# A change to a kernel

A Trainium2 kernel in raw Bass. Each change is traced through the code before it is run; then its result is given, and at the end why.

## The inputs

From the reference program:

~~~python
D_MODEL = 1024
BATCH = 1
SEQ = 256
DEPTH = 1
DEC_BATCH = 1
DEC_SEQ = 1024
PAST_LEN = 512
GRID_W = 64
D_A = D_MODEL
A_GROUPS = 4
A_CHUNK = 128
D_B = D_MODEL
POOL_WINDOWS = (2, 4, 8, 16)
B_GROUPS = len(POOL_WINDOWS)
B_GW = D_B // B_GROUPS
RET_HEADS = 4
RET_DV = D_MODEL // RET_HEADS
RET_DK = RET_DV // 2
RET_CHUNK = 128
PEER_HEADS = 8
PEER_NKEYS = 128
PEER_EXPERTS = PEER_NKEYS * PEER_NKEYS
PEER_DKEY = 256
PEER_TOPK = 16
PEER_BLOCK = 128
N_BRANCH = 3
EPS = 1e-6
IN_SPLITS = (D_A, D_A, D_B, RET_HEADS * RET_DK, RET_HEADS * RET_DK, RET_HEADS * RET_DV,
             RET_HEADS * RET_DV, RET_HEADS * RET_DV, N_BRANCH * D_MODEL)
IN_COLS = sum(IN_SPLITS)
IN_OFFSETS = tuple(int(o) for o in np.cumsum(IN_SPLITS)[:-1])
kernel_name = 'hybrid_gmlp_pool_retention_peer_flow_step'
_drawn_inputs = setup_inputs
def setup_inputs(seed: int = 0) -> dict:
    key = jax.random.key(seed)
    ks = jax.random.split(key, 21)
    f32 = jnp.float32
    nrm = lambda k, shape, s: jax.random.normal(k, shape, f32) * s
    base_logit = jnp.log(2.0 ** (5.0 + jnp.arange(RET_HEADS, dtype=f32)) - 1.0)
    return {
        'x_prompt': nrm(ks[0], (BATCH, SEQ, D_MODEL), 1.0),
        'x_sample': nrm(ks[1], (DEC_BATCH, DEC_SEQ, D_MODEL), 1.0),
        'state_ret': nrm(ks[2], (DEC_BATCH, DEPTH, 2, RET_HEADS, RET_DK, RET_DV), 1.0),
        'c': nrm(ks[3], (DEC_BATCH, D_MODEL), 1.0),
        'c_ctx': nrm(ks[4], (D_MODEL,), 1.0),
        'w_mod': nrm(ks[5], (DEPTH, D_MODEL, 6 * D_MODEL), 0.5 * D_MODEL ** -0.5),
        'b_mod': nrm(ks[6], (DEPTH, 6 * D_MODEL), 0.01),
        'norm_g': 1.0 + nrm(ks[7], (DEPTH, 2, D_MODEL), 0.02),
        'w_in': nrm(ks[8], (DEPTH, D_MODEL, IN_COLS), D_MODEL ** -0.5),
        'w_out': nrm(ks[9], (DEPTH, D_MODEL, D_MODEL), D_MODEL ** -0.5),
        'gmlp_ws': nrm(ks[10], (DEPTH, A_GROUPS, A_CHUNK, A_CHUNK), 0.5 * A_CHUNK ** -0.5),
        'gmlp_b': 1.0 + nrm(ks[11], (DEPTH, A_GROUPS, A_CHUNK), 0.02),
        'gmlp_ln_g': 1.0 + nrm(ks[12], (DEPTH, D_A), 0.02),
        'pool_w': nrm(ks[13], (DEPTH, B_GROUPS, B_GW, B_GW), B_GW ** -0.5),
        'pool_scale': 1.0 + nrm(ks[14], (DEPTH, D_B), 0.02),
        'ret_decay': base_logit[None, None, :] + nrm(ks[15], (DEPTH, 2, RET_HEADS), 0.1),
        'peer_wq': nrm(ks[16], (DEPTH, D_MODEL, PEER_HEADS * PEER_DKEY), D_MODEL ** -0.5),
        'peer_subkeys': nrm(ks[17], (DEPTH, PEER_HEADS, 2, PEER_NKEYS, PEER_DKEY // 2), (PEER_DKEY // 2) ** -0.5),
        'peer_u': nrm(ks[18], (DEPTH, PEER_EXPERTS, D_MODEL), D_MODEL ** -0.5),
        'peer_v': nrm(ks[19], (DEPTH, PEER_EXPERTS, D_MODEL), 0.5),
        'final_norm_g': 1.0 + nrm(ks[20], (D_MODEL,), 0.02),
    }
def setup_inputs(seed=0):
    import zlib
    import numpy as np
    out = dict(_drawn_inputs(seed))
    spreads = {}
    factors = {'gmlp_b': 200.0,
     'gmlp_ln_g': 200.0,
     'pool_scale': 140.678,
     'final_norm_g': 26.975,
     'state_ret': 23.272,
     'peer_wq': 5.366,
     'peer_subkeys': 5.408,
     'peer_u': 6.06,
     'peer_v': 5.387}
    for name, (base, spread) in spreads.items():
        noise = np.random.default_rng([zlib.crc32(name.encode()), seed]).standard_normal(out[name].shape)
        drawn = base * np.exp(spread * noise) if base else spread * noise
        out[name] = __import__('jax').numpy.asarray(drawn.astype(out[name].dtype))
    for name, factor in factors.items():
        out[name] = (out[name] * factor).astype(out[name].dtype)
    return out
~~~

## The kernel

This version passes the check below. Parts that the changes do not touch are left out, as marked.

~~~python
from contextlib import ExitStack
from dataclasses import dataclass
import numpy as np
import concourse.bass as bass
from concourse import mybir
ALU = mybir.AluOpType
ACT = mybir.ActivationFunctionType
AX = mybir.AxisListType
F32 = mybir.dt.float32
U32 = mybir.dt.uint32
P = 128
D = 1024
KD = D // P
CTX = 256
LAT = 1024
T = CTX + LAT
NC = T // P
CC = CTX // P
EPS = 1e-6
GRID_W = 64
WINDOWS = (2, 4, 8, 16)
G = len(WINDOWS)
GW = D // G
HEADS = 4
DK = 128
DV = 256
PH = 8
NK = 128
TOP = 16
# ... lines 30 to 35 stand in the diff
TMPS = 3
INS = 4
LHS = 8
KEEP = 6
ROWS = P
NR = NC * ROWS
ACT_LAG, PE_LAG = 1, 3
RANK_LAG = 3
LAST_PACE = 2.9
STAGES = ((0, 1), tuple(range(CC, NC)))
GROUPS = ((0, 1), (2, 3), (4, 5, 6), (7, 8, 9))
ORDER = tuple(c for cs in GROUPS for c in cs)
BASE = tuple(sum(len(cs) for cs in GROUPS[:k]) for k in range(len(GROUPS) + 1))
# ... lines 49 to 51 left out
    at = np.arange(n)
    return ((at[:, None] >= at[None, :] - a) & (at[:, None] <= at[None, :] + b)).astype(np.float64)
def pool_constants():
    rows = LAT // GRID_W
# ... lines 56 to 65 left out
def pool_sources(g, half):
    w = WINDOWS[g]
    a, b = w // 2, w - 1 - w // 2
    rows = LAT // GRID_W
    first, last = half * rows // 2 - a, (half + 1) * rows // 2 - 1 + b
    return range(max(first, 0) // 2, min(last, rows - 1) // 2 + 1)
def mirrored(G_, it, r):
    n = len(STAGES[G_])
    return it if r == 0 else n - 1 - it
# ... lines 75 to 85 stand in the diff
def gate_loads(p):
    return 1 + sum(of_latents(ORDER[n]) != of_latents(ORDER[n - 1]) for n in range(1, p + 1))
# ... lines 88 to 109 left out
class Plan:
    def __init__(self):
        self.front, self.units, self.last, self.at, self.ins = [], [], {}, {}, []
        self.tiles = self.norms = self.squares = self.gates = self.silus = 0
        self.scans = self.states = self.pools = 0
        self.ready, self.prepared, self.filler = {}, {}, iter(())
# ... lines 116 to 118 left out
    def add(self, kind, n=0, unit=None, unit_tiles=None, pe=0.0, act=0.0, dve=0.0, **kw):
        ev = Event(kind, n=n, t=self.tiles if n else -1, cost=(pe, act, dve), **kw)
        if unit is not None:
            if not self.units or self.units[-1] != unit:
                self.units.append(unit)
                ev.first = True
            ev.u = len(self.units) - 1
            self.last[ev.u] = self.tiles + (unit_tiles or n) - 1
        self.tiles += n
        self.front.append(ev)
        return ev
    def norm(self, ev):
        ev.q, self.norms = self.norms, self.norms + 1
    def square(self, ev):
        ev.s, self.squares = self.squares, self.squares + 1
    def gate(self, ev):
        ev.x, self.gates = self.gates, self.gates + 1
    def silu(self, ev):
        ev.y, self.silus = self.silus, self.silus + 1
    def takes(self, ev, what):
        ev.e = len(self.ins)
        self.ins.append(what)
    def hs(self, p):
        ev = self.add("hs", i=p, act=2.6, dve=2.6)
# ... lines 143 to 150 left out
    def fold(self, n):
        self.at["fold", n] = self.add("fold", 1, j=n, pe=1.2, dve=.2).t
    def stage(self, G_):
        cs = STAGES[G_]
# ... lines 155 to 193 left out
        for _ in self.filler:
            pass
        self.norm(self.add("on", g=G_, act=.2, dve=.4))
        step = 0
# ... lines 198 to 214 left out
    def fill(self):
        for _ in range(2):
# ... lines 217 to 219 left out
        ev = self.add("pw", n, g=G_, i=what[0], j=what[1], z=step, y=self.pools, pe=1.8 * n, dve=.7 * n)
        self.pools += n
        self.at["pw", G_, step] = ev.t + n - 1
    def group(self, k):
        cs = GROUPS[k]
# ... lines 225 to 230 left out
        ev = self.add("ln1", g=k, dve=.5)
# ... lines 232 to 295 left out
    def query(self, k, m):
        n, pairs = len(GROUPS[k]), 4 * len(GROUPS[k])
        tiles = (m < pairs) + (1 <= m <= pairs) + (2 <= m <= pairs + 1)
        ev = self.add("wq", tiles, ("wq", m // n, k) if m < pairs else None, unit_tiles=1, g=k, i=m,
                      pe=7.0 * (m < pairs) + 1.6 * (1 <= m <= pairs) + 1.0 * (m >= 2), act=1.2)
        if 2 <= m:
            self.at["rank", k, m - 2] = ev.t + tiles - 1
# ... lines 303 to 308 left out
    def ranking(self, k):
        cs = GROUPS[k]
        n, pairs = len(cs), 4 * len(cs)
        for m in range(RANK_LAG if k else 0):
            self.query(k, m)
            yield
        for m in range(pairs):
            if k and m + RANK_LAG < pairs + 2:
                self.query(k, m + RANK_LAG)
                yield
# ... lines 319 to 334 stand in the diff
            if p < 4:
                ev = self.add("mod", 1, ("wmod", p), j=p, pe=4.5, act=.6)
                self.at["mod", p] = ev.t
                if p:
                    self.fold(p - 1)
        self.fold(3)
# ... lines 341 to 351 left out
        for n, ev in enumerate(self.front):
# ... lines 353 to 355 left out
        start = {k: next(n for n, ev in enumerate(self.front) if ev.kind == "ln1" and ev.g == k)
                 for k in range(len(GROUPS))}
        for e, n in enumerate(takes):
            k = self.front[n].g
            at = start[k]
            if e >= INS:
                at = max(at, takes[e - INS])
# ... lines 363 to 369 stand in the diff
            total = sum(wall[a:b])
            rows = min(len(cs) * ROWS, total / LAST_PACE if k == len(GROUPS) - 1 else len(cs) * ROWS)
            spent = 0.0
            for n in range(a, b):
                spent += wall[n]
                due[n + 1] = BASE[k] * ROWS + rows * spent / total
        self.loaded, self.tail, self.x_at, self.gt_at, row = set(), [], 0, 0, 0
        for n, ev in enumerate(self.front):
# ... lines 378 to 387 left out
    def slot(self, R):
        return R % FEW if R < self.few else (FEW + R - self.few) % SLOTS
# ... lines 390 to 396 left out
    def row(self, R, n):
        self.events.append(Event("row", i=R))
        for ev in self.tail[:1]:
# ... lines 400 to 418 stand in the diff
        if p < NC and rows >= p * ROWS + 12:
            self.gt_at += 1
            if p == 0 or gate_loads(p) > gate_loads(p - 1):
                self.events.append(Event("ldg", p=p, c=ORDER[p]))
        p = self.x_at
        if p < NC and rows >= p * ROWS + 24:
            self.events.append(Event("ldx", p=p, c=ORDER[p]))
            self.x_at += 1
class Steps:
    def __init__(self, eng, sem):
        self.eng, self.sem, self.n = eng, sem, 0
    def step(self, ins):
        self.n += 1
        return ins.then_inc(self.sem, 1)
    def settle(self):
        if self.n:
            self.eng.wait_ge(self.sem, self.n)
    def link(self, ins):
        self.step(ins)
        self.settle()
def build(nc, a):
    plan = Plan()
    units, last, at, ins = plan.units, plan.last, plan.at, plan.ins
    with ExitStack() as ctx:
        def sb(name, shape, dt=F32):
            return ctx.enter_context(nc.sbuf_tensor(name, shape, dt))
# ... lines 445 to 466 left out
        S = view(12 * D, D, "p (r b d) -> p r b d", r=2, b=2)
# ... lines 468 to 487 left out
        inb = sb("inb", [P, INS, UW])
        junk = inb[:, 0:2, :].rearrange("p a n -> p (a n)")
# ... lines 490 to 504 stand in the diff
        cond = sb("cond", [P, KD * 2])
        sel = sb("sel", [P, 2])
# ... lines 507 to 526 left out
        mv = sb("mv", [P, 3, 2])
# ... lines 528 to 536 left out
        bp = sb("bp", [P, TOP], U32)
        ab = sb("ab", [P, 2, TOP], U32)
        abf = sb("abf", [P, 2, TOP])
        picked = sb("picked", [P, 2, TOP])
        iota16 = sb("iota16", [P, TOP])
        nmax = sb("nmax", [P, 2, 2])
# ... lines 543 to 548 stand in the diff
        hTd = nc.dram_tensor("hT_scratch", [NC, P, KD, P], F32, kind="Internal").ap()
        od = nc.dram_tensor("o_scratch", [NC, HEADS, P, 2, DV], F32, kind="Internal").ap()
        yd = nc.dram_tensor("pool_scratch", [NC, P, D], F32, kind="Internal").ap()
        x1d = nc.dram_tensor("x1_scratch", [NC, P, D], F32, kind="Internal").ap()
        h2d = nc.dram_tensor("h2_scratch", [NC, P, D], F32, kind="Internal").ap()
        m8d = nc.dram_tensor("mask_scratch", [HEADS, P, UW], F32, kind="Internal").ap()
        modd = nc.dram_tensor("mod_scratch", [8, D], F32, kind="Internal").ap()
# ... lines 556 to 562 stand in the diff
        full = [sem(f"full_{b}") for b in range(BANKS)]
        freed = [sem(f"freed_{b}") for b in range(BANKS)]
        unit_in = [sem(f"unit_in_{b}") for b in range(2)]
# ... lines 566 to 571 left out
        h2R_in = [sem(f"h2R_in_{b}") for b in range(2)]
        row_in = [sem(f"row_in_{b}") for b in range(SLOTS)]
        acc_free = [s["acc0_free"], s["acc1_free"]]
        def filled(eng, t):
            eng.wait_ge(full[t % BANKS], t // BANKS + 1)
        def emptied(eng, t):
            eng.wait_ge(freed[t % BANKS], t // BANKS + 1)
# ... lines 579 to 581 left out
            return 16 * sum(transfers(n) for n in range(u % 2, u + 1, 2))
        def before(G_, ctx_count, lat_count):
# ... lines 584 to 589 stand in the diff
        block = ctx.enter_context(nc.Block())
        @block.sync
        def _(sp):
            def load_unit(u):
# ... lines 594 to 608 left out
                else:
                    src = {"wmod": ("wmod", n), "head": ("whead", 2 * n), "head2": ("whead", 2 * n + 1),
# ... lines 611 to 621 left out
            for ev in plan.events:
# ... lines 623 to 677 left out
                elif k == "gin":
                    g = ev.g
                    cs = GROUPS[g]
# ... lines 681 to 701 left out
                elif k == "ln1":
                    g = ev.g
                    if g < 2:
                        G_ = FIRST[g]
# ... lines 706 to 724 left out
                for e in ev.loads:
# ... lines 726 to 728 left out
                    if what == "o":
                        src = od[c, n].rearrange("p r d -> p (r d)")
                    elif what == "yb":
                        src = yd[c][:, n * UW:(n + 1) * UW]
                    else:
                        src = a["x"][c][:, n * UW:(n + 1) * UW]
                    sp.dma_start(inb[:, e % INS, :], src).then_inc(in_in[e % INS], 16)
# ... lines 736 to 738 left out
        def _(pool):
# ... lines 740 to 754 left out
            st.step(g.iota(colf[:, 0:1], [[0, 1]], base=P - 1, channel_multiplier=-1,
                           allow_small_or_imprecise_dtypes=True))
            st.step(g.iota(colf[:, 1:2], [[0, 1]], base=0, channel_multiplier=1,
                           allow_small_or_imprecise_dtypes=True))
            st.step(g.iota(iota16[:, :], [[1, TOP]], base=0, channel_multiplier=0,
                           allow_small_or_imprecise_dtypes=True))
# ... lines 761 to 770 stand in the diff
            st.step(g.tensor_scalar(relf, relf, 0.0, None, ALU.max))
            st.step(g.tensor_scalar(relb, relb, 0.0, None, ALU.max))
            st.settle()
            pool.sem_inc(s["pool_consts"], 1)
            pool.wait_ge(s["exps_done"], 1)
            for h in range(HEADS):
                st.step(g.affine_select(out=m8[:, h, 0:P], in_=m8[:, h, 0:P], compare_op=ALU.is_ge,
                                        fill=0.0, base=0, pattern=[[1, P]], channel_multiplier=-1))
                st.step(g.affine_select(out=m8[:, h, P:2 * P], in_=m8[:, h, P:2 * P], compare_op=ALU.is_ge,
                                        fill=0.0, base=0, pattern=[[-1, P]], channel_multiplier=1))
# ... lines 781 to 793 stand in the diff
                    out=slot(R), out_offset=None, in_=a["peer"],
                    in_offset=bass.IndirectOffsetOnAxis(ap=idxR[:, p % KEEP, g2, col:col + 1], axis=0),
                ).then_inc(row_in[plan.slot(R)], 16)
        @block.scalar
        def _(eng):
            st = Steps(eng, s["act_step"])
            A_ = nc.scalar.activation
# ... lines 801 to 806 left out
            A_(scond[:, :, 0:2], cond.rearrange("p (k j) -> p k j", k=KD), ACT.Silu).then_inc(s["silu_done"], 1)
            eng.wait_ge(s["decay_in"], 1)
            A_(lg[:, 1, :], lg[:, 0, :], ACT.Exp, scale=-1.0).then_inc(s["lg_exp"], 1)
            eng.wait_ge(s["lg_u"], 1)
            A_(lg[:, 3, :], lg[:, 2, :], ACT.Ln).then_inc(s["lg_ln"], 1)
            eng.wait_ge(s["lg_done"], 1)
            eng.wait_ge(s["pool_consts"], 1)
            for r in range(2):
                for h in range(HEADS):
                    n = r * HEADS + h
                    col = lg[:, 5, n:n + 1]
# ... lines 818 to 822 left out
            eng.sem_inc(s["exps_done"], 1)
            def row(R):
                p, g2, pair, col, _ = row_of(R)
                n = R % LHS
                eng.wait_ge(s["gsm_done"], pair_number(p, pair) + 1)
                eng.wait_ge(s["dot_done"], R + 1)
                st.link(A_(gelus[:, n:n + 1], dots[:, n:n + 1], ACT.Gelu_apprx_tanh))
                st.link(A_(wgts[:, n:n + 1], gelus[:, n:n + 1], ACT.Copy,
                           scale=gsmR[:, p % KEEP, g2, col:col + 1]))
                if R >= LHS:
                    eng.wait_ge(s["row_free"], R - LHS + 1)
                A_(lhs[:, n, :], fold[:, :], ACT.Copy, scale=wgts[:, n:n + 1]).then_inc(s["w_done"], 1)
            def exps(z):
                b = z % 2
                eng.wait_ge(s["top_done"], 2 * z + 2)
# ... lines 838 to 840 left out
                last_exp.then_inc(s["exp_done"], 1)
            def root(q, n):
                eng.wait_ge(s["ms_done"], q + 1)
                A_(stds[:, q % 4, 0:n], mss[:, q % 4, 0:n], ACT.Sqrt).then_inc(s["std_done"], 1)
            for ev in plan.events:
                k, t = ev.kind, ev.t
                if k == "row":
                    if 0 <= ev.i - ACT_LAG < NR:
# ... lines 849 to 867 stand in the diff
                    if ev.p:
                        eng.wait_ge(s["y_out"], 16 * ev.p)
                    eng.dma_start(yb[:, :], x1d[ev.c]).then_inc(s["yx_in"], 16)
                elif k == "fa":
                    eng.wait_ge(s["y_sum"], ev.p + 1)
                    st.link(A_(ps[:, 1, :], yb[:, 0:UW], ACT.Square, accum_out=ysq[:, 0:1]))
                    A_(ps[:, 1, :], yb[:, UW:D], ACT.Square, accum_out=ysq[:, 1:2]).then_inc(s["y_sq"], 1)
                elif k == "fb":
                    eng.wait_ge(s["y_ms"], ev.p + 1)
                    A_(ysq[:, 4:5], ysq[:, 3:4], ACT.Sqrt).then_inc(s["y_std"], 1)
                elif k == "fc":
                    eng.wait_ge(s["y_done"], ev.p + 1)
                    eng.dma_start(a["y"][ev.c], yb[:, :]).then_inc(s["y_out"], 16)
# ... lines 881 to 888 left out
                elif k == "ht":
                    G_ = int(ev.i > 0)
# ... lines 891 to 905 left out
                elif k in ("hq", "hk"):
# ... lines 907 to 918 left out
                    A_(dst[:, ev.j * w:(ev.j + 1) * w], bank(t)[:, 0:w], ACT.Copy,
                       scale=1.0 if k == "hq" else float(DK ** -0.5)).then_inc(freed[t % BANKS], 1)
# ... lines 921 to 924 left out
                elif k == "sA":
# ... lines 926 to 934 left out
                    for r in range(2):
                        e = A_(kd[:, ev.i % 2, r, :], bank(t)[:, r * P:(r + 1) * P], ACT.Copy,
                               scale=kdec[:, r * HEADS + ev.h:r * HEADS + ev.h + 1])
# ... lines 938 to 955 left out
                elif k == "on":
                    eng.wait_ge(s["ms_done"], ev.q + 1)
                    here = slice(STAGES[ev.g][0], STAGES[ev.g][-1] + 1)
# ... lines 959 to 990 left out
                elif k == "rg":
# ... lines 992 to 994 left out
                    A_(tmp[:, ev.x % TMPS, :], bank(t), ACT.Tanh, scale=0.5).then_inc(s["gate_done"], 1)
                elif k == "tr":
                    filled(eng, t)
                    A_(mT[:, ev.j * UW:(ev.j + 1) * UW], bank(t), ACT.Copy).then_inc(freed[t % BANKS], 1)
                elif k == "h2a":
                    eng.wait_ge(s["in_free"], at["wo", ev.g, 1, len(GROUPS[ev.g]) - 1] + 1)
                    eng.wait_ge(s["sq_done"], ev.s)
                    A_(junk, X1[:, ev.i, :], ACT.Square, accum_out=sqs[:, ev.s % 4, 0:1]).then_inc(s["sq_done"], 1)
                elif k == "h2b":
                    root(ev.q, 1)
                elif k == "h2c":
                    for b in range(2):
                        filled(eng, t + b)
                        A_(h2T[:, ev.i, 4 * b:4 * b + 4, :], bank(t + b).rearrange("p (k n) -> p k n", k=4),
                           ACT.Copy).then_inc(freed[(t + b) % BANKS], 1)
                elif k == "wq":
                    m, pairs = ev.i, 4 * len(GROUPS[ev.g])
                    if m < pairs:
                        filled(eng, t)
                        A_(qp[:, m % 2, :], bank(t), ACT.Copy).then_inc(freed[t % BANKS], 1)
                    if 1 <= m <= pairs:
                        t1 = t + (m < pairs)
                        filled(eng, t1)
                        A_(qpT[:, (m - 1) % 2, :], bank(t1), ACT.Copy).then_inc(freed[t1 % BANKS], 1)
                    if ev.g == 0 and m >= 2:
                        t2 = at["rank", 0, m - 2]
                        filled(eng, t2)
# ... lines 1022 to 1027 stand in the diff
        def _(pe):
            mm, transpose = nc.tensor.matmul, nc.tensor.transpose
            def room(t):
                if t >= BANKS:
                    pe.wait_ge(freed[t % BANKS], t // BANKS)
            def group(out, pairs):
                for n, (lhsT, rhs) in enumerate(pairs):
                    done = mm(out, lhsT, rhs, start=n == 0, stop=n == len(pairs) - 1)
# ... lines 1036 to 1049 stand in the diff
            for ev in plan.events:
                k, t = ev.kind, ev.t
                if k == "row":
# ... lines 1053 to 1058 left out
                if k == "mod":
# ... lines 1060 to 1064 left out
                    done.then_inc(full[t % BANKS], 1)
                elif k == "late":
                    room(t)
                    w2 = ring[:, ev.u % 2, :].rearrange("p (m k n) -> p m k n", m=2, k=KD)
                    for m in range(2):
                        for kk in (0, 2, 4, 6, 1, 3, 5, 7):
# ... lines 1071 to 1076 stand in the diff
                    emptied(pe, at["mod", ev.j])
                    for b in range(4):
                        done = mm(bank(t)[:, 2 * b:2 * b + 2], modrow[:, ev.j % 2, b * P:(b + 1) * P], sel[:, :],
                                  start=True, stop=True)
                    done.then_inc(full[t % BANKS], 1)
                elif k == "pack":
                    room(t)
                    pe.wait_ge(s["pk_done"], 1)
                    transpose(bank(t)[0:HALF, 0:P], pk.rearrange("p j v b -> p (j v b)"),
                              ident[:, :]).then_inc(full[t % BANKS], 1)
                elif k == "ht":
# ... lines 1088 to 1093 left out
                    done.then_inc(full[t % BANKS], 1)
                elif k in ("hq", "hk"):
                    room(t)
                    n = min(UW, width[ev.g])
                    if ev.g:
                        pe.wait_ge(s["hl_in"], 16 * (NC - CC))
# ... lines 1100 to 1102 left out
                    group(bank(t)[:, 0:n], [(w[:, kk, c0:c0 + P], hT[ev.g][:, kk, ev.j * n:(ev.j + 1) * n])
                                            for kk in range(KD)]).then_inc(full[t % BANKS], 1)
# ... lines 1105 to 1112 left out
                elif k == "sA":
                    cs = [mirrored(ev.g, ev.i, r) for r in range(2)]
# ... lines 1115 to 1123 left out
                    for r in range(2):
                        here = slice(cs[r] * P, (cs[r] + 1) * P)
# ... lines 1126 to 1128 left out
                elif k == "sB":
                    cs = [mirrored(ev.g, ev.i, r) for r in range(2)]
# ... lines 1131 to 1171 left out
                elif k == "pw":
# ... lines 1173 to 1175 left out
                    for n in range(ev.n):
                        room(t + n)
                        for c2 in range(2):
                            pairs = []
                            for b in range(2):
                                if ev.g:
                                    src = tmp[:, (2 * ev.z + b) % TMPS, (2 * n + c2) * P:(2 * n + c2 + 1) * P]
# ... lines 1183 to 1201 left out
                elif k == "mix":
                    pe.wait_ge(s["zv_done"], ev.p + 1)
                    for j in range(2):
                        room(t + j)
                        for b in range(2):
                            g2 = 2 * j + b
# ... lines 1208 to 1236 left out
                elif k == "wq":
# ... lines 1238 to 1256 left out
                    if 2 <= m <= 4 * n + 1:
                        pair = (m - 2) // n
# ... lines 1259 to 1266 left out
        def _(dve):
# ... lines 1268 to 1272 left out
            dve.sem_inc(s["decay_in"], 1)
            dve.wait_ge(s["lg_exp"], 1)
            st.link(v.tensor_scalar(lg[:, 2, :], lg[:, 1, :], 1.0, None, ALU.add))
            dve.sem_inc(s["lg_u"], 1)
# ... lines 1277 to 1284 left out
            dve.sem_inc(s["lg_done"], 1)
            def mod_columns(t, first_block):
                filled(dve, t)
                v.tensor_tensor(mod[:, first_block:first_block + 4, :],
                                bank(t)[:, 0:8].rearrange("p (b j) -> p b j", b=4),
                                bmod[:, first_block:first_block + 4].unsqueeze(2).to_broadcast([P, 4, 2]),
                                ALU.add).then_inc(freed[t % BANKS], 1)
            def mean_squares(q, n):
                v.tensor_scalar(mss[:, q % 4, 0:n], sqs[:, q_square[q] % 4, 0:n], 1.0 / D, EPS, ALU.mult,
                                ALU.add).then_inc(s["ms_done"], 1)
            q_square = {ev.q: ev.s for ev in plan.front if ev.q >= 0 and ev.s >= 0}
            def inverse_roots(q, n):
                dve.wait_ge(s["std_done"], q + 1)
# ... lines 1298 to 1309 stand in the diff
                st.link(v.max(out_v[:, 0:8], values))
                st.step(v.max_index(out_i[:, 0:8], out_v[:, 0:8], values))
                st.link(v.match_replace(spare, out_v[:, 0:8], values, LOWEST))
                st.link(v.max(out_v[:, 8:16], spare))
                st.link(v.max_index(out_i[:, 8:16], out_v[:, 8:16], spare))
            def rank_sides(ev):
# ... lines 1316 to 1323 left out
                if ev.g and ev.j:
                    dve.sem_inc(freed[ev.y % BANKS], 1)
            def rank_sums(ev):
                b, hd = ev.z % 2, ev.j
# ... lines 1328 to 1332 left out
                v.tensor_scalar(nmax[:, b, hd:hd + 1], best[:, 0:1], -1.0, None, ALU.mult
                                ).then_inc(s["top_done"], 1)
            def experts(ev):
# ... lines 1336 to 1338 left out
                st.link(v.tensor_copy(abf[:, :, :], ab[:, :, :]))
                st.link(v.tensor_tensor(hot[:, :, :, :],
                                        abf[:, :, :].unsqueeze(3).to_broadcast([P, 2, TOP, TOP]),
                                        iota16[:, :].unsqueeze(1).unsqueeze(1).to_broadcast([P, 2, TOP, TOP]),
                                        ALU.is_equal))
# ... lines 1344 to 1373 stand in the diff
                    if ev.i < NR:
                        row(ev.i)
# ... lines 1376 to 1392 stand in the diff
                    dve.sem_inc(s["acc1_free"], 1)
                    st.link(v.tensor_tensor(ysq[:, 2:3], ysq[:, 0:1], ysq[:, 1:2], ALU.add))
                    v.tensor_scalar(ysq[:, 3:4], ysq[:, 2:3], 1.0 / D, EPS, ALU.mult,
                                    ALU.add).then_inc(s["y_ms"], 1)
                elif k == "fb":
                    dve.wait_ge(s["y_std"], ev.p + 1)
                    st.link(v.reciprocal(ysq[:, 5:6], ysq[:, 4:5]))
                    v.scalar_tensor_tensor(out=yb[:, :], in0=yb[:, :], scalar=ysq[:, 5:6], in1=fg[:, :],
                                           op0=ALU.mult, op1=ALU.mult).then_inc(s["y_done"], 1)
                elif k == "hs":
# ... lines 1403 to 1405 left out
                    for c in range(2):
                        here = xin[ev.i][:, c, :]
                        done = v.tensor_scalar(here, here, rsts[:, ev.q % 4, c:c + 1], None, ALU.mult)
                    done.then_inc(s["x_done"], 1)
                elif k == "fold":
                    mod_columns(t, 4 * ev.j)
                    if ev.j == 3:
                        emptied(dve, t)
                        v.scalar_tensor_tensor(out=s1[:, :, :], in0=mod[:, 8:16, :], scalar=1.0,
                                               in1=ng[:, 0:8].unsqueeze(2).to_broadcast([P, KD, 2]),
                                               op0=ALU.add, op1=ALU.mult).then_inc(s["mod_done"], 1)
# ... lines 1417 to 1472 left out
                elif k == "on":
                    here = slice(STAGES[ev.g][0], STAGES[ev.g][-1] + 1)
# ... lines 1475 to 1479 left out
                elif k == "pw":
# ... lines 1481 to 1484 left out
                    scale = psc[:, ev.i * GW:(ev.i + 1) * GW].unsqueeze(1).to_broadcast([P, 2, GW])
# ... lines 1486 to 1518 left out
                elif k == "mix":
                    dve.wait_ge(s["tmp_free"], at["ga", ev.g, 1, ev.i] + 1)
                    for j in range(2):
                        filled(dve, t + j)
                        for b in range(2):
                            g2 = 2 * j + b
# ... lines 1525 to 1532 left out
                elif k == "rg":
# ... lines 1534 to 1539 left out
                    for r in range(2):
                        part = slice(r * DV, (r + 1) * DV)
# ... lines 1542 to 1558 left out
                elif k == "gb":
# ... lines 1560 to 1562 left out
                    v.scalar_tensor_tensor(out=gate, in0=gate, scalar=1.0, in1=inb[:, ev.e % INS, :],
                                           op0=ALU.add, op1=ALU.mult).then_inc(s["in_free"], 1)
# ... lines 1565 to 1567 left out
                elif k == "wo":
                    dst = X1[:, ev.i, ev.j * UW:(ev.j + 1) * UW]
                    filled(dve, t)
                    dve.wait_ge(s["gm_in"], 48 * (ev.g + 1))
                    v.tensor_tensor(dst, bank(t), gmod[:, 0, ev.j * UW:(ev.j + 1) * UW], ALU.mult
                                    ).then_inc(freed[t % BANKS], 1)
# ... lines 1574 to 1580 left out
                elif k == "h2b":
# ... lines 1582 to 1589 left out
                    v.tensor_tensor(h, h, gmod[:, 2, :], ALU.add).then_inc(s["h2_done"], 1)
                elif k == "topa":
                    rank_sides(ev)
                elif k == "topb":
                    rank_sums(ev)
# ... lines 1595 to 1604 stand in the diff
def columns_of(x):
    x = x.reshape(-1, x.shape[-1] // P, P)
# ... lines 1607 to 1623 left out
        at = gm0 + 2 * D + h * DV
# ... lines 1625 to 1671 left out
~~~

## The check

Each version is built for the chip and then run in the instruction-level simulator with its race detector on. The run must end, and the outputs must be finite and agree with the reference within bounds. A version can fail by a data race, a semaphore race, a deadlock, NaN or inf, wrong values, a read of memory that it has not written, or a refusal by the build. The simulator fills memory that was never written with NaN and refuses most reads of bytes that still belong to an earlier tile.

## Change 1, to the kernel above

~~~diff
--- before.py
+++ after.py
@@ -30,6 +30,8 @@
 UW = 512
 LOWEST = -3.0e38
 HALF = P // 2
+QT = P // 4
+PICKS = TOP // 4
 SLOTS = 8
 FEW = 6
 BANKS = 6
@@ -75,11 +77,13 @@
 def of_latents(c):
     return int(c >= CC)
 def row_of(R):
-    p, rr = divmod(R, ROWS)
-    pair, g, qq = rr // 32, rr // 16 % 2, rr % 16
-    return p, g, pair, pair * 16 + qq, 2 * pair + qq // 8
+    p, n = divmod(R, ROWS)
+    g, pair = 2 * (n // HALF) + n // 8 % 2, n // 16 % 4
+    return p, g, pair, 8 * pair + n % 8, 2 * pair + n // PICKS % 2
 def last_row(p, g):
-    return p * ROWS + 96 + 16 * g + 15
+    return p * ROWS + HALF * (g // 2) + 48 + 8 * (g % 2) + 7
+def h2_load(p, g):
+    return 2 * p + g // 2 + 1
 def pair_number(p, pair):
     k = next(k for k in range(len(GROUPS)) if p < BASE[k + 1])
     return 4 * BASE[k] + pair * len(GROUPS[k]) + p - BASE[k]
@@ -319,16 +323,29 @@
             pair, i = divmod(m, n)
             for hd in range(2):
                 for part in "abc":
-                    ev = self.add("top" + part, g=k, i=m, h=2 * pair + hd, j=hd, c=cs[i], p=BASE[k] + i,
-                                  z=4 * BASE[k] + m, y=self.at["rank", k, m],
-                                  act=.8 * (hd == 0 and part == "c"), dve=3.3)
-                    if part == "c" and hd == 0 and m:
-                        before, ib = divmod(m - 1, n)
-                        ev.ready = (BASE[k] + ib, before)
+                    self.add("top" + part, g=k, i=m, h=2 * pair + hd, j=hd, c=cs[i], p=BASE[k] + i,
+                             z=4 * BASE[k] + m, y=self.at["rank", k, m],
+                             act=.8 * (hd == 0 and part == "c"), dve=2.8)
                     yield
-        ev = self.add("gsm", g=k, z=4 * BASE[k] + pairs - 1, act=.8, dve=2.0)
-        ev.ready = (BASE[k] + n - 1, 3)
+                    if m and hd == 0 and part == "c":
+                        self.moved(k, m - 1)
+                        yield
+                    if m and hd == 1 and part == "a":
+                        self.laid(k, m - 1)
+                        yield
+        self.add("gsm", g=k, z=4 * BASE[k] + pairs - 1, act=.8, dve=1.0)
+        self.moved(k, pairs - 1)
+        self.laid(k, pairs - 1)
         yield
+    def moved(self, k, m):
+        pair, i = divmod(m, len(GROUPS[k]))
+        z = 4 * BASE[k] + m
+        self.at["mv", z] = self.add("mv", 1, g=k, p=BASE[k] + i, j=pair, z=z, pe=1.6, act=.3).t
+    def laid(self, k, m):
+        pair, i = divmod(m, len(GROUPS[k]))
+        z = 4 * BASE[k] + m
+        ev = self.add("mw", g=k, p=BASE[k] + i, j=pair, z=z, y=self.at["mv", z], dve=.3)
+        ev.ready = (BASE[k] + i, pair)
     def make_front(self):
         for p in (0, 1, 2, 3, 4):
             self.hs(p)
@@ -363,7 +380,7 @@
             self.front[at].loads += (e,)
     def merge(self):
         wall = [max(ev.cost) for ev in self.front]
-        starts = [self.ready[BASE[k], int(len(cs) > 2)] for k, cs in enumerate(GROUPS)] + [len(self.front)]
+        starts = [self.ready[BASE[k], 2 * (len(cs) > 2)] for k, cs in enumerate(GROUPS)] + [len(self.front)]
         due = [0.0] * (len(self.front) + 1)
         for k, cs in enumerate(GROUPS):
             a, b = starts[k], starts[k + 1]
@@ -400,19 +417,22 @@
             self.events.append(ev)
         self.tail = self.tail[1:]
         p = (R - PE_LAG) // ROWS
-        for g in range(2):
+        for g in range(4):
             if R >= PE_LAG and R - PE_LAG == last_row(p, g):
                 self.events.append(Event("ev", p=p, c=ORDER[p], j=g))
-                if g:
+                if g == 3:
                     self.tail = [Event(kind, p=p, c=ORDER[p]) for kind in ("fa", "fb", "fc")]
         if R == NR + PE_LAG - 1:
             self.events += self.tail
         self.spare(R + 1, n)
+    @staticmethod
+    def quarter_before(p, g):
+        return (p, g - 2) if g >= 2 else (p - 1, g + 2)
     def spare(self, rows, n):
         for p in range(NC):
-            for g in range(2):
+            for g in range(4):
                 if (p, g) not in self.loaded and self.prepared[p] <= n and (
-                        p == 0 or rows >= last_row(p - 1, g) + 2):
+                        h2_load(p, g) == 1 or rows >= last_row(*self.quarter_before(p, g)) + 2):
                     self.loaded.add((p, g))
                     self.events.append(Event("ldh", p=p, c=ORDER[p], j=g))
         p = self.gt_at
@@ -490,15 +510,15 @@
         psc = inb[:, 2:4, :].rearrange("p a n -> p (a n)")
         H2 = [lng, tmp[:, 0:2, :].rearrange("p a n -> p (a n)")]
         ident = sb("ident", [P, P])
-        fold = sb("fold", [P, HALF])
-        lhs = sb("lhs", [P, LHS, HALF])
+        fold = sb("fold", [P, QT])
+        lhs = sb("lhs", [P, LHS, QT])
         h2R = sb("h2R", [P, 2, D])
         fg = sb("fg", [P, D])
         yb = sb("yb", [P, D])
-        gt2 = sb("gt2", [P, UW])
+        gt2 = sb("gt2", [P, GW])
         mix = sb("mix", [P, G * P])
-        idxR = sb("idxR", [P, KEEP, 2, HALF], U32)
-        gsmR = sb("gsmR", [P, KEEP, 2, HALF])
+        idxR = sb("idxR", [P, KEEP, 4, QT], U32)
+        gsmR = sb("gsmR", [P, KEEP, 4, QT])
         dots = sb("dots", [P, LHS])
         gelus = sb("gelus", [P, LHS])
         wgts = sb("wgts", [P, LHS])
@@ -543,6 +563,7 @@
         es = sb("es", [P, 2, 2, TOP])
         esum = sb("esum", [P, 2, 2])
         rsum = sb("rsum", [P, 2])
+        vals = sb("vals", [P, 2, 4, 2, 2, PICKS])
         ps = ctx.enter_context(nc.psum_tensor("ps", [P, 8, 512], F32))
         def bank(t):
             return ps[:, 2 + t % BANKS, :]
@@ -556,7 +577,7 @@
         names = """const_in silu_done pool_consts decay_in lg_exp lg_u lg_ln lg_done exps_done mask_done
             m8_out m8_in mod_done pk_done modd_out lng_in subk_in psc_in pw_in hT_out hg_in state_in state_out
             sm_done state_done zero_done zv_done sq_done ms_done std_done x_done tmp_free gate_done in_free
-            h2_done gm_in hl_in cond_done top_done exp_done gsm_done idx_done dot_done w_done row_free
+            h2_done gm_in hl_in cond_done top_done exp_done gsm_done val_done idx_done dot_done w_done row_free
             acc0_free acc1_free gt2_in yx_in y_sum y_sq y_ms y_std y_done y_out
             act_step dve_step pool_step""".split()
         s = {n: sem(n) for n in names}
@@ -584,6 +605,10 @@
             return 0 if G_ == FIRST[0] else (ctx_count, lat_count)[FIRST[0]]
         def scans_by(G_, h=HEADS):
             return before(G_, HEADS * CC, HEADS * (NC - CC)) + len(STAGES[G_]) * h
+        def sums(g):
+            return ps[:, g // 2, g % 2 * GW:(g % 2 + 1) * GW]
+        def moved(t):
+            return bank(t)[:, 0:4 * 4 * PICKS].rearrange("p (g v n) -> p g v n", g=4, v=2)
         def slot(R):
             return slots[:, plan.slot(R), :]
         last_rank = at["rank", 0, 4 * len(GROUPS[0]) - 1]
@@ -761,10 +786,9 @@
             st.settle()
             st.step(g.affine_select(out=ident[:, :], in_=ident[:, :], compare_op=ALU.not_equal, fill=1.0,
                                     base=0, pattern=[[-1, P]], channel_multiplier=1))
-            st.link(g.affine_select(out=fold[:, :], in_=fold[:, :], compare_op=ALU.not_equal, fill=1.0,
-                                    base=0, pattern=[[-1, HALF]], channel_multiplier=1))
-            st.step(g.affine_select(out=fold[:, :], in_=fold[:, :], compare_op=ALU.not_equal, fill=1.0,
-                                    base=-HALF, pattern=[[-1, HALF]], channel_multiplier=1))
+            for b in range(4):
+                st.link(g.affine_select(out=fold[:, :], in_=fold[:, :], compare_op=ALU.not_equal, fill=1.0,
+                                        base=-QT * b, pattern=[[-1, QT]], channel_multiplier=1))
             for b in range(4):
                 st.link(g.affine_select(out=sel[:, :], in_=sel[:, :], compare_op=ALU.not_equal, fill=1.0,
                                         base=-32 * b, pattern=[[-1, 2]], channel_multiplier=1))
@@ -781,13 +805,13 @@
             st.settle()
             pool.sem_inc(s["mask_done"], 1)
             for R in range(NR):
-                p, g2, pair, col, head = row_of(R)
+                p, g2, pair, col, _ = row_of(R)
                 if R == 0:
                     pool.wait_ge(s["m8_out"], 16)
                     pool.wait_ge(s["hT_out"], 16 * (NC - CC))
                 if R == plan.few:
-                    pool.wait_ge(s["idx_done"], 8 * BASE[1])
-                pool.wait_ge(s["idx_done"], 2 * pair_number(p, pair) + head % 2 + 1)
+                    pool.wait_ge(s["idx_done"], 4 * BASE[1])
+                pool.wait_ge(s["idx_done"], pair_number(p, pair) + 1)
                 if plan.displaced(R) >= 0:
                     pool.wait_ge(s["row_free"], plan.displaced(R) + 1)
                 g.indirect_dma_start(
@@ -849,19 +873,19 @@
                         row(ev.i - ACT_LAG)
                 elif k == "ldh":
                     eng.wait_ge(h2_out[ev.c], 16)
-                    if ev.p:
-                        eng.wait_ge(s["dot_done"], last_row(ev.p - 1, ev.j) + 1)
-                    for i in range(2):
-                        eng.dma_start(h2R[i * HALF:(i + 1) * HALF, ev.j, :],
-                                      h2d[ev.c][ev.j * HALF:(ev.j + 1) * HALF, :]).then_inc(h2R_in[ev.j], 16)
+                    if h2_load(ev.p, ev.j) > 1:
+                        eng.wait_ge(s["dot_done"], last_row(*plan.quarter_before(ev.p, ev.j)) + 1)
+                    for i in range(4):
+                        eng.dma_start(h2R[i * QT:(i + 1) * QT, ev.j % 2, :],
+                                      h2d[ev.c][ev.j * QT:(ev.j + 1) * QT, :]).then_inc(h2R_in[ev.j % 2], 16)
                 elif k == "ldg":
                     eng.wait_ge(s["modd_out"], 16)
                     if ev.p:
                         eng.wait_ge(s["y_done"], ev.p)
                     v = 4 * of_latents(ev.c) + 3
-                    for i in range(2):
-                        src = modd[v:v + 1, i * UW:(i + 1) * UW]
-                        eng.dma_start(gt2[i * HALF:(i + 1) * HALF, :], src.to_broadcast([HALF, UW])
+                    for i in range(4):
+                        src = modd[v:v + 1, i * GW:(i + 1) * GW]
+                        eng.dma_start(gt2[i * QT:(i + 1) * QT, :], src.to_broadcast([QT, GW])
                                       ).then_inc(s["gt2_in"], 16)
                 elif k == "ldx":
                     eng.wait_ge(x1_out[ev.c], 16)
@@ -1022,6 +1046,12 @@
                         A_(score[:, m - 2, :], bank(t2), ACT.Copy).then_inc(freed[t2 % BANKS], 1)
                 elif k == "topc" and ev.j == 0 and ev.i:
                     exps(ev.z - 1)
+                elif k == "mv":
+                    filled(eng, t)
+                    if ev.p >= KEEP:
+                        eng.wait_ge(s["w_done"], (ev.p - KEEP + 1) * ROWS)
+                    A_(gsmR[:, ev.p % KEEP, :, 8 * ev.j:8 * ev.j + 8], moved(t)[:, :, 1, :],
+                       ACT.Copy).then_inc(s["gsm_done"], 1)
                 elif k == "gsm":
                     exps(ev.z)
         @block.tensor
@@ -1036,14 +1066,14 @@
                 return done
             def row(R):
                 p, g2, _, _, _ = row_of(R)
-                n = R % ROWS
-                start, stop = n == 16 * g2, n == 96 + 16 * g2 + 15
+                n = R % HALF
+                start, stop = n == 8 * (g2 % 2), n == 48 + 8 * (g2 % 2) + 7
                 pe.wait_ge(s["w_done"], R + 1)
                 if start and p:
-                    pe.wait_ge(acc_free[g2], p)
-                for j in range(2):
-                    done = mm(ps[j * HALF:(j + 1) * HALF, g2, :], lhs[:, R % LHS, :],
-                              slot(R)[:, D + j * UW:D + (j + 1) * UW], start=start, stop=stop)
+                    pe.wait_ge(acc_free[g2 // 2], p)
+                for j in range(4):
+                    done = mm(sums(g2)[j * QT:(j + 1) * QT, :], lhs[:, R % LHS, :],
+                              slot(R)[:, D + j * GW:D + (j + 1) * GW], start=start, stop=stop)
                 done.then_inc(s["row_free"], 1)
             pe.wait_ge(s["silu_done"], 1)
             pe.wait_ge(s["pool_consts"], 1)
@@ -1071,6 +1101,17 @@
                             b = kk // 2
                             done = mm(bank(t)[32 * b:32 * b + 32, m * DV:(m + 1) * DV], scond[:, kk, :], w2[:, m, kk, :],
                                       start=kk % 2 == 0, stop=kk % 2 == 1)
+                    done.then_inc(full[t % BANKS], 1)
+                elif k == "mv":
+                    room(t)
+                    pe.wait_ge(s["val_done"], ev.z + 1)
+                    for g2 in range(4):
+                        there = slice(g2 * QT, (g2 + 1) * QT)
+                        for i in range(4):
+                            done = mm(bank(t)[i * QT:(i + 1) * QT, 4 * g2 * PICKS:4 * (g2 + 1) * PICKS],
+                                      ident[there, there],
+                                      vals[there, ev.z % 2, i, :, :, :].rearrange("p v h s -> p (v h s)"),
+                                      start=True, stop=True)
                     done.then_inc(full[t % BANKS], 1)
                 elif k == "fold":
                     room(t)
@@ -1298,12 +1339,12 @@
                 st.link(v.reciprocal(rsts[:, q % 4, 0:n], stds[:, q % 4, 0:n]))
             def row(R):
                 p, g2, _, _, _ = row_of(R)
-                dve.wait_ge(h2R_in[g2], 32 * (p + 1))
+                dve.wait_ge(h2R_in[g2 % 2], 64 * h2_load(p, g2))
                 dve.wait_ge(row_in[plan.slot(R)], 16 * plan.use(R))
                 if R >= LHS:
                     dve.wait_ge(s["w_done"], R - LHS + 1)
                 u = slot(R)[:, 0:D]
-                v.tensor_tensor_reduce(out=u, in0=u, in1=h2R[:, g2, :], scale=1.0, scalar=0.0,
+                v.tensor_tensor_reduce(out=u, in0=u, in1=h2R[:, g2 % 2, :], scale=1.0, scalar=0.0,
                                        op0=ALU.mult, op1=ALU.add,
                                        accum_out=dots[:, R % LHS:R % LHS + 1]).then_inc(s["dot_done"], 1)
             def top16(values, spare, out_v, out_i):
@@ -1344,30 +1385,22 @@
                 st.link(v.tensor_tensor(hot[:, :, :, :], hot[:, :, :, :],
                                         tf[:, :, :].unsqueeze(2).to_broadcast([P, 2, TOP, TOP]), ALU.mult))
                 st.link(v.tensor_reduce(picked[:, :, :], hot[:, :, :, :], AX.X, ALU.add))
-                if p >= KEEP:
-                    dve.wait_ge(s["w_done"], (p - KEEP + 1) * ROWS)
-                for g2 in range(2):
-                    for i in range(2):
-                        here = picked[g2 * HALF:(g2 + 1) * HALF, :, :].rearrange("p v (q i) -> p v i q", i=2)
-                        done = v.scalar_tensor_tensor(
-                            out=idxR[i * HALF:(i + 1) * HALF, p % KEEP, g2, ev.h * 8:ev.h * 8 + 8],
-                            in0=here[:, 0, i, :], scalar=float(NK), in1=here[:, 1, i, :],
-                            op0=ALU.mult, op1=ALU.add)
-                done.then_inc(s["idx_done"], 1)
-                dve.wait_ge(s["idx_done"], 2 * ev.z + ev.j + 1)
-            def softmax(z, p, pair):
+                if ev.z >= 2:
+                    filled(dve, at["mv", ev.z - 2])
+                here = picked.rearrange("p v (i s) -> p v i s", i=4)
+                st.step(v.scalar_tensor_tensor(out=vals[:, ev.z % 2, :, 0, ev.j, :], in0=here[:, 0, :, :],
+                                               scalar=float(NK), in1=here[:, 1, :, :],
+                                               op0=ALU.mult, op1=ALU.add))
+            def softmax(z):
                 b = z % 2
                 dve.wait_ge(s["exp_done"], z + 1)
                 st.link(v.reciprocal(rsum[:, :], esum[:, b, :]))
                 for hd in range(2):
-                    for g2 in range(2):
-                        for i in range(2):
-                            there, h = slice(g2 * HALF, (g2 + 1) * HALF), 2 * pair + hd
-                            done = v.tensor_scalar(
-                                gsmR[i * HALF:(i + 1) * HALF, p % KEEP, g2, h * 8:h * 8 + 8],
-                                es[there, b, hd, :].rearrange("p (q i) -> p i q", i=2)[:, i, :],
-                                rsum[there, hd:hd + 1], None, ALU.mult)
-                done.then_inc(s["gsm_done"], 1)
+                    st.step(v.tensor_scalar(vals[:, b, :, 1, hd, :],
+                                            es[:, b, hd, :].rearrange("p (i s) -> p i s", i=4),
+                                            rsum[:, hd:hd + 1], None, ALU.mult))
+                st.settle()
+                dve.sem_inc(s["val_done"], 1)
             for ev in plan.events:
                 k, t = ev.kind, ev.t
                 if k == "row":
@@ -1376,17 +1409,17 @@
                 elif k == "ev":
                     p, g2 = ev.p, ev.j
                     dve.wait_ge(s["row_free"], last_row(p, g2) + 1)
-                    dve.wait_ge(s["gt2_in"], 32 * gate_loads(p))
+                    dve.wait_ge(s["gt2_in"], 64 * gate_loads(p))
                     dve.wait_ge(s["yx_in"], 16 * (p + 1))
-                    st.link(v.tensor_tensor(ps[:, g2, :], ps[:, g2, :], gt2[:, :], ALU.mult))
-                    here = slice(g2 * HALF, (g2 + 1) * HALF)
-                    for j in range(2):
-                        part = yb[here, j * UW:(j + 1) * UW]
-                        st.step(v.tensor_tensor(part, part, ps[j * HALF:(j + 1) * HALF, g2, :], ALU.add))
+                    st.link(v.tensor_tensor(sums(g2), sums(g2), gt2[:, :], ALU.mult))
+                    here = slice(g2 * QT, (g2 + 1) * QT)
+                    for j in range(4):
+                        part = yb[here, j * GW:(j + 1) * GW]
+                        st.step(v.tensor_tensor(part, part, sums(g2)[j * QT:(j + 1) * QT, :], ALU.add))
                     st.settle()
-                    if g2 == 0:
+                    if g2 == 1:
                         dve.sem_inc(s["acc0_free"], 1)
-                    else:
+                    elif g2 == 3:
                         dve.sem_inc(s["y_sum"], 1)
                 elif k == "fa":
                     dve.wait_ge(s["y_sq"], ev.p + 1)
@@ -1595,10 +1628,17 @@
                 elif k == "topc":
                     experts(ev)
                     if ev.j == 0 and ev.i:
-                        pair, i = divmod(ev.i - 1, len(GROUPS[ev.g]))
-                        softmax(ev.z - 1, BASE[ev.g] + i, pair)
+                        softmax(ev.z - 1)
+                elif k == "mw":
+                    filled(dve, ev.y)
+                    if ev.p >= KEEP:
+                        dve.wait_ge(s["w_done"], (ev.p - KEEP + 1) * ROWS)
+                    st.link(v.tensor_copy(idxR[:, ev.p % KEEP, :, 8 * ev.j:8 * ev.j + 8], moved(ev.y)[:, :, 0, :]))
+                    dve.sem_inc(s["idx_done"], 1)
+                    dve.wait_ge(s["gsm_done"], ev.z + 1)
+                    dve.sem_inc(freed[ev.y % BANKS], 1)
                 elif k == "gsm":
-                    softmax(ev.z, BASE[ev.g + 1] - 1, 3)
+                    softmax(ev.z)
 def units_of(w):
     n = w.shape[1] // UW
     return np.ascontiguousarray(w.reshape(KD, P, n, UW).transpose(2, 1, 0, 3)).reshape(n, P, KD * UW)
~~~

### Trace

1. Hunks in order.
 - Constants: QT=32, PICKS=4.
 - `row_of`, `last_row`, `h2_load`: four token quarters g per tile instead of two halves.
 - `ranking`, `moved`, `laid`: new events "mv" (one PSUM tile) and "mw". `ready` moves to "mw".
 - `merge`: the start pair becomes 2 or 0.
 - `row`/`spare`: four "ev" and four "ldh" per tile.
 - SBUF: `fold`, `lhs`, `gt2`, `idxR`, `gsmR` reshaped; `vals` added (512 B).
 - `val_done` added; `sums`, `moved` views added.
 - Pool: `fold` built from four diagonals; `idx_done` counts pairs.
 - ACT: `ldh`, `ldg` use four transfers; "mv" copies to `gsmR`.
 - PE: `row` writes four column blocks into `sums(g2)`; "mv" matmuls added.
 - DVE: `row`, `experts`, `softmax`, "ev", "mw" changed.

2. `row_of`, p=0. n=0..7 gives g=0, pair 0; n=8..15 gives g=1, pair 0; n=16..23 gives g=0, pair 1; n=48..55 is g=0, pair 3; n=56..63 is g=1, pair 3; n=64 starts g=2; n=127 is g=3. `last_row(0,g)` is 55, 63, 119, 127, which agrees. The column is 8·pair+n%8 and a quarter uses columns 0..31, matching `[.., 4, QT]`.

3. Do the index columns match? "mv" sends `vals[there, b, i, v, h, s]` as 16 columns per g2, so `moved(t)` is (g, v, 8) with 8 = h·4+s. A token has 16 picks per head: `i` of 4 sits in partition block i, s of 4 in the column. `row_of` takes h as n//4%2, which agrees. Indices below 16384 are whole numbers sent through identity matmuls. The reshaping closes.

4. `vals` reuse. `experts` of z writes slot z%2 after `filled(dve, at["mv", ev.z - 2])`. "mv" for m-2 was emitted at m-1's first topc, so it precedes. `softmax(z)` writes the other half of the slot, then `st.settle()` and `val_done`; PE waits for `ev.z + 1`. Both heads are written before that, since softmax of m-1 follows both topc of m-1. Closes.

5. `idx_done` and `gsm_done`. z = 4·BASE[k]+pair·n+i equals `pair_number`, so both count in order. The pool waits for pair_number+1, and 4·BASE[1]=8 at R=few is the first group's eight pairs. "mw" waits `gsm_done` before its single `freed`, so both readers of the bank are finished. ACT's wait on its own `w_done` before "mv" for p=6 needs 128 rows; group 2's ranking runs after rows of BASE[1]=2 begin, that is 256. For p=9 it needs 512, and group 3's ranking, with its "mv" for p=9, runs after row 512. Exact merge lines are partly left out; nothing printed shows a cycle.

6. `h2R`. Quarters g and g+2 share slot g%2. Loads on slot 0: (0,0) is 1, (0,2) is 2, (1,0) is 3; each adds 4·16=64, and DVE waits 64·`h2_load`. Load (0,2) waits `dot_done` 56; the last reader of slot 0 before it is row 55. Load (1,1) waits for row 127, and its first use is row 136. The previous load was fully awaited by the dots already counted, so no mixed increments. `gt2_in` likewise is 64 per load. Closes.

7. PSUM accumulation. Before, each g2 had its own bank: `ps[j * HALF:.., g2, :]`. Now `return ps[:, g // 2, g % 2 * GW:(g % 2 + 1) * GW]` puts g=0 and g=1 in bank 0, columns 0..255 and 256..511, on all four quadrants through j. Are the two groups open together? By step 2 yes: rows 0..7 g=0, 8..15 g=1, 16..23 g=0.
 `start, stop = n == 8 * (g2 % 2), ...`: row 0 has start for g=0, row 8 has start for g=1.

8. What does row 8's start do? The Trainium skill (PSUM) states that a first matmul clears the written bits of the whole 2 KiB bank on each quadrant it writes, whichever columns it names, and that a matmul without the flag overwrites where the bit is clear. Trace quadrant 0 of bank 0:
 - row 0: bits cleared, columns 0..255 written, bits set there;
 - rows 1..7: added;
 - row 8: bits of all 512 columns cleared, columns 256..511 written;
 - rows 9..15: added to g=1;
 - row 16 (g=0, start false): bits of columns 0..255 are clear, so its product overwrites the sum of rows 0..7;
 - rows 17..23, 32..39, 48..55: added.
 Final g=0 holds 24 of its 32 rows. g=1 is whole, since row 16 carries no clear. Could j ordering rescue it? All four j of row 8 cover the same four quadrants as row 0's j, so no block escapes. Bank 1 repeats it: row 72 clears g=2's bits and row 80 overwrites rows 64..71.

9. Size of the loss. Each row carries four experts per token, so the lost eight rows are 32 of 128 experts: heads 0 and 1 entirely, for tokens of quarters 0 and 2, in every tile. The remaining y is `yb` plus a sum missing a quarter of its terms, before the final norm. `peer_u` and `peer_v` are drawn with factors 6.06 and 5.387, so the term is not negligible. The values stay finite, and nothing later reconstructs them. Another interleaved accumulation, "late", has its open groups on different quadrants and finishes m=0 before m=1, so it never meets this.

10. A second question on the same banks: "ev" for g=0 waits `row_free` 56, then `v.tensor_tensor(sums(g2), sums(g2), gt2[:, :], ALU.mult)` reads and writes bank 0. By that event DVE has already issued dots through row 58, so ACT can finish weights for 56..58 and PE may write rows 56..58 into columns 256..511 of bank 0 at that time. `acc_free` is waited only at starts. Bytes are disjoint, so there is no byte race, but the bank is shared without order: a possible collision by that page, depending on timing.

11. "mv" on ACT and "mw" on DVE both read bank(t) after `filled`; the `gsm_done` wait follows DVE's copy. These reads are unordered on one bank too, another possible collision. In PE's "mv", g2=0..3 use 32-row stationary tiles and write the same output quadrants i, so different row tiles reach one bank; the same page warns of that as well. Each of these hinges on overlap in time.

12. Operand legality. "ev" adds an SBUF `part` at quadrant g2 and PSUM at quadrant j: one PSUM input and one SBUF input, so the two-SBUF-input quadrant rule is not met. `sums` outputs have 256 fp32 columns, inside one bank. `fold` and `ident` are written by the pool, and PE waits `pool_consts`.

13. Weighing. The overwrite of steps 7 to 9 occurs on every schedule, in every tile, starting at row 16. The bank sharing of steps 10 and 11 is a real hazard that could be reported as a PSUM conflict instead, but it rests on overlap. The run should end with finite outputs in which half the tokens lack the contributions of heads 0 and 1, outside the bounds.

Verdict before the run: it gives wrong values (chance of passing: 5 in 100).

### Result

The version failed with a data race.

~~~text
PsumBankConflict: PSUM bank conflict (core 0): PE WRITE(ps) and the earlier PE WRITE(ps) both use PSUM bank 6, partitions 0-31, and nothing orders them: the earlier instruction is PE instruction #1006 and engine PE is only synchronized with PE instructions through #1005. PSUM collision: two Tensor Engine matmuls from different row tiles (stationary operands at SBUF partitions 0 and 32, tiling mode 32x32) write the same PSUM bank quadrant (partitions 0-31 and 0-31) without ordering. The PE array runs different row tiles of one tiling mode concurrently; on trn2 this is NRT error 1004 (PSUM_COLLISION) at 4 or more fp32 columns per matmul and silently wrong sums at 1-2 columns.
Prior Instruction I-20944 :  PE Matmult wait:S[val_done]>=1 out=[dt.float32@ps_set+3072:[[4096, 32], [1, 16]]] in=[dt.float32@vals_set:[[128, 32], [1, 16]], dt.float32@ident_set:[[128, 32], [1, 32]]] start_tensor_calc=True stop_tensor_calc=True tile_size=(32, 32) tile_position=(0, 0) 
Current Instruction I-20948 :  PE Matmult out=[dt.float32@ps_set+3088:[[4096, 32], [1, 16]]] in=[dt.float32@vals_set+4096:[[128, 32], [1, 16]], dt.float32@ident_set+4128:[[128, 32], [1, 32]]] start_tensor_calc=True stop_tensor_calc=True tile_size=(32, 32) tile_position=(32, 0) 
~~~

## Trying a fix

Step 11 found it: I-20944 is "mv" with g2=0, i=0, at tile_position (0, 0); I-20948 is g2=1, i=0, at (32, 0), sixteen columns on in bank 6. Every stationary slice must span all rows. Steps 8, 10 and 11's reader overlap are mended too.

~~~diff
--- before.py
+++ after.py
@@ -419,5 +419,5 @@
         p = (R - PE_LAG) // ROWS
         for g in range(4):
-            if R >= PE_LAG and R - PE_LAG == last_row(p, g):
+            if R >= PE_LAG and R - PE_LAG == last_row(p, g | 1):
                 self.events.append(Event("ev", p=p, c=ORDER[p], j=g))
                 if g == 3:
@@ -1068,5 +1068,5 @@
                 p, g2, _, _, _ = row_of(R)
                 n = R % HALF
-                start, stop = n == 8 * (g2 % 2), n == 48 + 8 * (g2 % 2) + 7
+                start, stop = n == 0, n == 48 + 8 * (g2 % 2) + 7
                 pe.wait_ge(s["w_done"], R + 1)
                 if start and p:
@@ -1110,6 +1110,6 @@
                         for i in range(4):
                             done = mm(bank(t)[i * QT:(i + 1) * QT, 4 * g2 * PICKS:4 * (g2 + 1) * PICKS],
-                                      ident[there, there],
-                                      vals[there, ev.z % 2, i, :, :, :].rearrange("p v h s -> p (v h s)"),
+                                      ident[:, there],
+                                      vals[:, ev.z % 2, i, :, :, :].rearrange("p v h s -> p (v h s)"),
                                       start=True, stop=True)
                     done.then_inc(full[t % BANKS], 1)
@@ -1409,5 +1409,5 @@
                 elif k == "ev":
                     p, g2 = ev.p, ev.j
-                    dve.wait_ge(s["row_free"], last_row(p, g2) + 1)
+                    dve.wait_ge(s["row_free"], last_row(p, g2 | 1) + 1)
                     dve.wait_ge(s["gt2_in"], 64 * gate_loads(p))
                     dve.wait_ge(s["yx_in"], 16 * (p + 1))
@@ -1634,7 +1634,7 @@
                     if ev.p >= KEEP:
                         dve.wait_ge(s["w_done"], (ev.p - KEEP + 1) * ROWS)
+                    dve.wait_ge(s["gsm_done"], ev.z + 1)
                     st.link(v.tensor_copy(idxR[:, ev.p % KEEP, :, 8 * ev.j:8 * ev.j + 8], moved(ev.y)[:, :, 0, :]))
                     dve.sem_inc(s["idx_done"], 1)
-                    dve.wait_ge(s["gsm_done"], ev.z + 1)
                     dve.sem_inc(freed[ev.y % BANKS], 1)
                 elif k == "gsm":
~~~

`ident[:, there]` selects the same 32 rows of `vals` with one full row tile. One start per bank lets the odd quarter overwrite cleared bits. Both "ev" of a bank follow its last row, and `acc_free` orders the next start. "mw" reads after ACT. Delaying "ev" to the pair's last row adds no wait on dots not yet issued. The remaining risk is a tile or row deadlock in left-out merge lines, or a bank conflict not printed. Chance of passing: 83 in 100.

The patched version stopped with an error in the simulator.

~~~text
RuntimeError: I-22047: start=False matmul into ps outside an open accumulation group in that PSUM bank (none started, already stopped, or the data belongs to another group): missing start=True?
~~~

### A second try, on top of the first

The first fault is gone; the first try's accumulation patch fell short. It let a start by one quarter serve another in the same bank. The odd quarter first writes at row 8 with start=False; row 56 does so after g=0 stopped at row 55, as the message describes. The number I-22047 alone does not tell the row. The change's `sums` puts g=0 and g=1, interleaved by eight rows, in one bank. Each open group needs a bank of its own. With bank g % 2 and column half g // 2, g=0 owns bank 0 through row 55 and g=2 follows from row 64; bank 1 alternates likewise. Each start must wait for the bank's previous quarter, numbered by `h2_load`, and ACT's "fa" scratch in bank 1 must precede the next tile's g=1.

~~~diff
--- before.py
+++ after.py
@@ -419,5 +419,5 @@
         p = (R - PE_LAG) // ROWS
         for g in range(4):
-            if R >= PE_LAG and R - PE_LAG == last_row(p, g | 1):
+            if R >= PE_LAG and R - PE_LAG == last_row(p, g):
                 self.events.append(Event("ev", p=p, c=ORDER[p], j=g))
                 if g == 3:
@@ -607,5 +607,5 @@
             return before(G_, HEADS * CC, HEADS * (NC - CC)) + len(STAGES[G_]) * h
         def sums(g):
-            return ps[:, g // 2, g % 2 * GW:(g % 2 + 1) * GW]
+            return ps[:, g % 2, g // 2 * GW:(g // 2 + 1) * GW]
         def moved(t):
             return bank(t)[:, 0:4 * 4 * PICKS].rearrange("p (g v n) -> p g v n", g=4, v=2)
@@ -1068,8 +1068,8 @@
                 p, g2, _, _, _ = row_of(R)
                 n = R % HALF
-                start, stop = n == 0, n == 48 + 8 * (g2 % 2) + 7
+                start, stop = n == 8 * (g2 % 2), n == 48 + 8 * (g2 % 2) + 7
                 pe.wait_ge(s["w_done"], R + 1)
-                if start and p:
-                    pe.wait_ge(acc_free[g2 // 2], p)
+                if start and h2_load(p, g2) > 1:
+                    pe.wait_ge(acc_free[g2 % 2], h2_load(p, g2) - 1)
                 for j in range(4):
                     done = mm(sums(g2)[j * QT:(j + 1) * QT, :], lhs[:, R % LHS, :],
@@ -1409,5 +1409,5 @@
                 elif k == "ev":
                     p, g2 = ev.p, ev.j
-                    dve.wait_ge(s["row_free"], last_row(p, g2 | 1) + 1)
+                    dve.wait_ge(s["row_free"], last_row(p, g2) + 1)
                     dve.wait_ge(s["gt2_in"], 64 * gate_loads(p))
                     dve.wait_ge(s["yx_in"], 16 * (p + 1))
@@ -1418,7 +1418,9 @@
                         st.step(v.tensor_tensor(part, part, sums(g2)[j * QT:(j + 1) * QT, :], ALU.add))
                     st.settle()
-                    if g2 == 1:
+                    if g2 % 2 == 0:
                         dve.sem_inc(s["acc0_free"], 1)
-                    elif g2 == 3:
+                    elif g2 == 1:
+                        dve.sem_inc(s["acc1_free"], 1)
+                    else:
                         dve.sem_inc(s["y_sum"], 1)
                 elif k == "fa":
~~~

Every group now opens and stops in its bank before the next starts there. While "ev" reads one bank, rows write the other. `acc0_free` rises after g=0 and g=2, `acc1_free` after g=1 and at "fa": two per tile each, matching `h2_load` minus one. Row 64 is issued to PE after "ev" of g=0, and row 136 after "fa", so no cycle appears. A left-out use of these semaphores or a later hidden fault remains the risk. Chance of passing: 86 in 100.

The patched version passed the check.

The last run confirms that no conflict or refused accumulation remains (the patched version was not run on a chip); no hunk was tested alone. The patch cures the fault. Rows 64 and 72 now wait for "ev" of g=0 and g=1, and "mw" copies after ACT: those overlaps are given up, none of the change. "Every stationary slice must span all rows" is too strong: waits between row tiles would also order them. So is "Each open group needs a bank of its own": open groups on different quadrants of one bank do not disturb each other, as "late" shows in versions that pass the check.

## Why change 1 failed

The deciding rule stands in the message and in the Trainium skill (PSUM): different row tiles must not write one bank quadrant at the same time, and software must order them. The skill measures error 1004 at 4 or more fp32 columns; with 16 columns each, these matmuls fall on a chip in the range of that error. PE queue order does not serialise row tiles.

The second run shows another rule: the simulator refuses a start=False matmul written as these are in a bank quadrant with no open group. By the skill, one start on the first matmul issued in a bank quadrant can serve groups on disjoint columns, so that refusal is stricter than the chip's bits. Two starts in interleaved groups, as in the change, would still lose sums.

Before the change, DVE moved the values with no such matmuls, and `ps[j * HALF:(j + 1) * HALF, g2, :]` gave each half its own bank.

The trace in hindsight. Step 11 went wrong. It saw that "different row tiles reach one bank", then dismissed it with "hinges on overlap in time". Nothing orders these writes, and TensorE runs different row tiles concurrently by design. Step 13 then ranked the hazard below the overwrite. Order was computable: rows need `idx_done`, which "mw" raises only after "mv", so the first "mv" precedes even row 0.

Step 13's "The run should end with finite outputs" is false too: the run stopped at "mv".

Steps 7 and 8 hold as a second fault by the bank-wide clearing that step 8 cites, but no run reached the wrong values of step 9. In the patched version g=0 and g=2 follow each other in bank 0, g=1 and g=3 in bank 1, and `acc_free` releases each bank twice per tile. That layout also removes step 10's collision. Step 11's ACT and DVE reads of one bank are ordered there, because "mw" waits for `gsm_done` before its copy.

To carry over. When a change adds matmuls whose stationary operands start at different 32-row partitions, list the PSUM bank and quadrant each writes. Two row tiles of one tiling mode on one bank quadrant with no wait or explicit drain between them are a conflict, whatever the columns and the queue order. Then list which accumulation groups are open together in each bank quadrant. Two that interleave there must not both start; a separate bank or quadrant for each avoids the clash.
